# A change to a kernel

A Trainium2 kernel in raw Bass. Each change is traced through the code before it is run; then its result is given, and at the end why.

## The inputs

From the reference program:

~~~python
D_MODEL = 2048
BATCH = 1
SEQ = 512
DEPTH = 1
P_DIM = 256
CONV_CH = 1024
CONV_WIDTH = 31
ATTN_HEADS = 8
ATTN_HEAD_DIM = 64
ATTN_V_DIM = 2 * ATTN_HEAD_DIM
Q_BLOCK = 128
N_BRANCHES = 2
PEER_HEADS = 8
PEER_N_KEYS = 128
PEER_N_EXPERTS = PEER_N_KEYS * PEER_N_KEYS
PEER_KEY_DIM = 256
PEER_HALF = PEER_KEY_DIM // 2
PEER_TOPK = 16
TOKEN_BLOCK = 128
LN_EPS = 1e-5
ALPHA = (2.0 * DEPTH) ** 0.25
BETA = (8.0 * DEPTH) ** -0.25
COL_CONV = 2 * CONV_CH
COL_Q = ATTN_HEADS * 2 * ATTN_HEAD_DIM
COL_K = ATTN_HEADS * 2 * ATTN_HEAD_DIM
COL_V = ATTN_HEADS * ATTN_V_DIM
COL_GATE = N_BRANCHES * D_MODEL
IN_COLS = COL_CONV + COL_Q + COL_K + COL_V + COL_GATE
SPLITS = (COL_CONV, COL_CONV + COL_Q, COL_CONV + COL_Q + COL_K, COL_CONV + COL_Q + COL_K + COL_V)
kernel_name = "hybrid_conv_diffattn_peer_deepnorm"
~~~

The reference program's inputs, by name, type and shape:

~~~text
x: float32 [1, 512, 2048]
p: float32 [1, 1, 512, 256]
w_in: float32 [1, 2048, 9216]
b_gate: float32 [1, 4096]
conv_dw_w: float32 [1, 31, 1, 1024]
conv_dw_b: float32 [1, 1024]
conv_ln_g: float32 [1, 1024]
conv_ln_b: float32 [1, 1024]
conv_w_out: float32 [1, 1024, 2048]
attn_lambda_q1: float32 [1, 64]
attn_lambda_k1: float32 [1, 64]
attn_lambda_q2: float32 [1, 64]
attn_lambda_k2: float32 [1, 64]
attn_subln_g: float32 [1, 128]
attn_w_o: float32 [1, 1024, 2048]
w_out: float32 [1, 2048, 2048]
ln1_g: float32 [1, 2048]
ln1_b: float32 [1, 2048]
peer_w_q: float32 [1, 2048, 2048]
peer_sub_keys: float32 [1, 8, 2, 128, 128]
peer_u: float32 [1, 16384, 2048]
peer_v: float32 [1, 16384, 2048]
ln2_g: float32 [1, 2048]
ln2_b: float32 [1, 2048]
ple_w_proj: float32 [1, 256, 2048]
ple_w_gate: float32 [1, 2048, 2048]
ple_b_gate: float32 [1, 2048]
~~~

## The kernel

This version passes the check below. Parts that the changes do not touch are left out, as marked.

~~~python
from contextlib import ExitStack
import concourse.bass as bass
from concourse import mybir
P = 128
F32 = mybir.dt.float32
F32R = mybir.dt.float32r
U32 = mybir.dt.uint32
ALU = mybir.AluOpType
ACT = mybir.ActivationFunctionType
AX = mybir.AxisListType
D = 2048
T = 512
TT = T // P
KD = D // P
CH = 1024
NH = 8
W = 31
NK = 128
TOPK = 16
PH = 8
ALPHA = 2.0 ** 0.25
LAM0 = 0.2
EPS = 1e-5
# ... lines 24 to 41 left out
NB = B8 + 2 * U8
NU = NB // 2
AHEAD = 4
FIRST_GATE_TAIL = 3 * NH
TD = T - P
NX = 32
TU = TD - NX
NJ = P // NX
NP = PH * TOPK
NRT = 6
PRE = 8
SOFT = 3
POST = PRE + 8 * NRT
RING = 4
NXP = NP // NJ
NUP = NXP + NP
N_TOP, N_REST = 4, 4
NCAND = N_TOP * TOPK + (TOPK - N_TOP) * N_REST
V_ROWS = [(0, 0, 0, 1, 2, 2, 2, 2), (1, 1, 1, 2, 1, 2, 1, 2), (1, 2, 1, 2, 1, 2, 1, 2), (1, 2, 1, 2, 1, 2, 1, 2),
          (1, 1, 1, 2, 1, 1, 1, 2), (1, 2, 1, 2, 1, 2, 1, 2), (1, 1, 1, 1, 0, 0, 0, 0)]
V_EARLY, V_LOOPED, V_EVE, V_LAST = 4, 4, 5, 6
V_PER = sum(V_ROWS[V_LOOPED])
V_START = [sum(sum(r) for r in V_ROWS[:n]) for n in range(V_EARLY + 1)]
V_START += [V_START[V_LOOPED] + 10 * V_PER]
V_START += [V_START[V_EVE] + sum(V_ROWS[V_EVE])]
assert V_START[V_LAST] + sum(V_ROWS[V_LAST]) == NUP
assert V_START[V_LOOPED] % 4 == 0 and 2 * V_PER % 4 == 0 and V_START[V_EARLY - 1] >= NXP
NTG = 24
TILE_DOTS = [j % 4 != 3 for j in range(32)]
POST_DOTS = [j % 5 != 4 and j < 20 for j in range(4 * (64 - POST))]
assert sum(TILE_DOTS) == NTG and NTG * NRT + sum(POST_DOTS) == NUP and NTG % RING == 0
assert NTG < NXP <= 2 * NTG
PUTS = 3 * NP
PUT_ROW = [6 + 150 * j // PUTS for j in range(PUTS)]
SUM_BLOCKS = 200
PUT_HEADS = [(a, h) for h in range(7) for a in (0, 1)]
PUT_HEADS += [(2, 0), (0, 7), (2, 1), (1, 7)] + [(2, h) for h in range(2, 8)]
PUT_ORDER = [(a, h * TOPK + k) for a, h in PUT_HEADS for k in range(TOPK)]
assert sorted(PUT_ORDER) == [(a, n) for a in range(TD // P) for n in range(NP)]
LEAD = 2
DVE_LO = B5 + 4 * PRE
C_BIAS, C_LNG, C_LNB, C_SLOPE, NCPAR = W, W + 1, W + 2, W + 3, W + 5
V_LN1G, V_LN1B, V_LN2G, V_LN2B, V_PLEB, V_BG, V_SUB = 0, 16, 32, 48, 64, 80, 112
NPV = 113
def build(nc, ws, xT, pT, cpar, pvec, lamT, keysT, u_tab, v_tab, out):
    out2 = out.rearrange("b t d -> (b t) d")
    gate_sp = nc.dram_tensor("gate_spill", (2 * KD, P, T), F32).ap()
    eg_sp = nc.dram_tensor("expert_spill", (NK, P, 2, TU), F32).ap()
    eg_flat = eg_sp.rearrange("k p c (t o) -> (k p c t) o", o=1)
    with ExitStack() as ctx:
        def sem(name):
            return ctx.enter_context(nc.semaphore(name))
        KB = 1024
        base = 16512
        size = 212832 - 64
        ctx.enter_context(nc.sbuf_tensor("arena", [P, size // 4], F32))
        def at(name, offset, shape, dt=F32):
            n = 4
            for s in shape[1:]:
                n *= s
            assert offset + n <= size, (name, offset + n, size)
            return nc.alloc_sbuf_tensor_at(name, shape, dt, offset=base + offset)
        o_raw, o_whi, o_wlo, o_ahi, o_alo, o_r, o_s, o_c = [
            k * KB for k in (0, 16, 32, 48, 80, 112, 144, 176)]
# ... lines 106 to 127 left out
        def small(name, shape, dt=F32):
            n = 4
            for s in shape[1:]:
                n *= s
            t = at(name, c[0], shape, dt)
            c[0] += (n + 31) // 32 * 32
            return t
        ident = small("ident", [P, P])
        ones = small("ones", [P, P])
        iota = small("iota", [P, NK])
        par = small("par", [P, NH, NCPAR])
        pv = small("pv", [P, NPV])
        lamv = small("lamv", [64, 4])
        lamp = small("lamp", [64, 2])
        lame = small("lame", [P, 2])
        nlam = small("nlam", [P, 1])
        sub8 = small("sub8", [P, 1])
        eps = small("eps", [P, 1])
        gcol = small("gcol", [P, TD // P])
        sel = small("sel", [P, NX])
        o_phase = c[0]
        glu = small("glu", [P, W - 1 + T])
        sg = small("sg", [P, T])
        sc = small("sc", [P, 2, T])
        aN = small("aN", [P, T])
        cur = small("cur", [P, NCPAR])
        nmx = small("nmx", [P, 2])
        sums = small("sums", [P, 2])
        rcp = small("rcp", [P, 2])
        rl = small("rl", [P, 1])
        ssq = small("ssq", [P, TT])
        rms = small("rms", [P, TT])
        rrms = small("rrms", [P, TT])
        assert c[0] <= o_phase + 12 * KB
        acc = sc[:, 0]
        o_after_ln = o_phase + 12 * KB
# ... lines 164 to 167 left out
        junk = small("junk", [P, P])
        zero = small("zero", [P, TU])
        assert c[0] <= size
        c[0] = o_s
# ... lines 172 to 208 left out
        grcp = small("grcp", [P, TT * PH])
        assert c[0] <= o_s + 16 * KB
        c[0] = o_s + 16 * KB
        know = small("know", [P, 2, TT, PH, TOPK])
        bpos = small("bpos", [P, TT, PH, TOPK], U32)
        pick = small("pick", [P, 2, TT, PH, TOPK])
        gn = small("gn", [P, TT, PH, TOPK])
        pab = small("pab", [P, 4, 2 * NP], U32)
        assert c[0] <= o_c
        c[0] = o_after_ln
        pabf = small("pabf", [P, 4, 2 * NP])
        pij = small("pij", [P, 2, 2 * NP])
        term = small("term", [P, 2, 2 * NP])
        assert c[0] <= o_after_ln + 8 * KB
        c[0] = o_phase
        gd = small("gd", [P, NP])
        idf = small("idf", [P, NP])
        idx = small("idx", [P, NP], U32)
        hd = small("hd", [P, NP])
        xg = small("xg", [P, 2, NXP])
        hx = small("hx", [P, NXP])
        goff = small("goff", [P, TD // P, NP], U32)
        gval = small("gval", [P, TD // P, NP])
        o_route = c[0]
        gflat = small("gflat", [P, TD // P, NP])
        gone = small("gone", [P, TD // P, NP])
        same = small("same", [P, 3, NP])
        xsrc = small("xsrc", [P, 2, NP])
        c[0] = o_route
        hg = small("hg", [P, 2, 2, 2, TU])
        wt = small("wt", [P, 2, TU])
        o_route_end = c[0]
        c[0] = max(c[0], o_after_ln + 8 * KB)
        hst = small("hst", [P, 2, TU])
        msum2 = at("msum2", o_after_ln, [P, T])
        sqo = [sqe, at("sqo1", o_xr, [P, 2, T]), at("sqo2", o_after_ln + 4 * KB, [P, 2, T])]
        sqsum = [at("sqsum0", o_mt, [P, T]), at("sqsum1", o_mt, [P, T]), at("sqsum2", o_after_ln + 2 * KB, [P, T])]
        o_p = c[0]
        c[0] = o_p
        assert c[0] <= size
        c[0] = o_after_ln
        sig = small("sig", [P, 2, T])
        yT = small("yT", [P, 2, T])
        phi = at("phi", c[0], [P, 2, T], F32R)
        yn = small("yn", [P, 2, TT, P])
        assert c[0] >= o_p
        pin = at("pin", c[0], [P, 2, T])
        plo = small("plo", [P, 2, T], F32R)
        assert c[0] <= size
        ps = [ctx.enter_context(nc.psum_tensor(f"bank{i}", [P, T], F32)) for i in range(4)]
        quad = ctx.enter_context(nc.psum_tensor("quad", [P, D], F32))
# ... lines 260 to 293 left out
        evac2 = sem("evac2")
        gl_in = [sem("gl_in0"), sem("gl_in1")]
        mix_ok = sem("mix_ok")
        xr_in = [sem("xr_in0"), sem("xr_in1")]
        res_ok = sem("res_ok")
        keys_in = sem("keys_in")
        evac4 = sem("evac4")
        sc_full = sem("sc_full")
        sc_free = sem("sc_free")
        zero_out = sem("zero_out")
        soft_in = sem("soft_in")
        soft_exp = sem("soft_exp")
        offs_ok = sem("offs_ok")
        sum_ok = sem("sum_ok")
        put = [sem(f"put{a}") for a in range(TD // P)]
        evac5 = sem("evac5")
        gelu_out = [sem("gelu_out0"), sem("gelu_out1")]
        hg_first = [sem(f"hg_first{i}") for i in range(2)]
        hg_in = [sem(f"hg_in{i}") for i in range(2)]
        x1t_full = sem("x1t_full")
        x1e_full = sem("x1e_full")
        x1e_ok = sem("x1e_ok")
        x1t_ok = sem("x1t_ok")
        xsrc_ok = sem("xsrc_ok")
        xg_in = sem("xg_in")
        hx_ok = sem("hx_ok")
        hx_gelu = sem("hx_gelu")
        rows_used = sem("rows_used")
        rows_in = [sem(f"rows_in{i}") for i in range(RING)]
        dots_ok = sem("dots_ok")
        hd_gelu = sem("hd_gelu")
# ... lines 325 to 343 left out
        block = ctx.enter_context(nc.Block())
        @block.sync
        def _(sp):
            def load_unit(u, s):
                nxt = sp.snap(u + 2)
                for half in range(2):
                    sp.wait_ge(lo_done, 2 * u + (half + 1))
                    sp.dma_start(raw[:, s, half], ws[nxt, :, half]).then_inc(raw_in[2 * s + half], 16)
# ... lines 352 to 361 left out
            with sp.Fori(0, NK // 4) as i:
# ... lines 363 to 365 left out
                sp.dma_start(eg_sp[bass.ds(k4, 4), :, 1].rearrange("k p t -> p k t"),
                             zero[:].unsqueeze(1).broadcast_to((P, 4, TU))).then_inc(zero_out, 16)
            with sp.Fori(NK // 4, (U1 + U1T) // 2) as i:
                for s in range(2):
                    load_unit(2 * i + s, s)
            def load_gates(j, s):
                j = sp.snap(j)
                sp.dma_start(gl[:, s, 0], gate_sp[j]).then_inc(gl_in[s], 16)
                sp.dma_start(gl[:, s, 1], gate_sp[j + KD]).then_inc(gl_in[s], 16)
# ... lines 375 to 387 left out
            def load_x(j, s):
                j = sp.snap(j)
                sp.dma_start(xr[:, s], xT[:, j]).then_inc(xr_in[s], 16)
# ... lines 391 to 402 left out
            def expert_loads(first, n):
                with sp.Fori(0, n) as i:
                    for s in range(2):
                        load_unit(2 * i + first + (B4 // 2 + s), s)
            def load_hg(k, s):
                k2 = sp.snap(k * 2)
                sp.dma_start(hg[:, s], eg_sp[bass.ds(k2, 2)].rearrange("k p c t -> p k c t")
                             ).then_inc(hg_in[s], 16)
# ... lines 411 to 415 left out
            def group_loads(g, first=False, hg_pairs=4):
                for k in range(8):
                    if first and k == 1:
                        for s in range(2):
                            sp.wait_ge(gelu_out[s], 16 * U5 // 2)
                    load_unit(g * 8 + (B6 // 2 + k), k % 2)
                    if k % 2 == 1 and k // 2 < hg_pairs:
                        sp.wait_ge(wt_ok, g * 8 + (8 + k + 1))
                        load_hg(sp.snap(g * 4 + (6 + k // 2)), k // 2 % 2)
            group_loads(0, first=True)
            with sp.Fori(1, 14) as g:
                group_loads(g)
            group_loads(14, hg_pairs=2)
            for k in range(8):
                load_unit(B6 // 2 + 15 * 8 + k, k % 2)
            with sp.Fori(0, (U7 + U8) // 2 - 1) as i:
                for s in range(2):
                    load_unit(2 * i + (B7 // 2 + s), s)
            for s in range(2):
                sp.wait_ge(out_done[s], 16 * KD // 2)
        @block.gpsimd
        def _(pool):
            nc.gpsimd.memset(ones[:], 1.0)
            nc.gpsimd.memset(eps[:], EPS)
            nc.gpsimd.memset(zero[:], 0.0)
            nc.gpsimd.iota(gcol[:], [[P, TD // P]], base=TU, channel_multiplier=1,
                           allow_small_or_imprecise_dtypes=True)
            nc.gpsimd.memset(ident[:], 0.0)
            nc.gpsimd.memset(glu[:, 0:W - 1], 0.0)
            nc.gpsimd.iota(iota[:], [[1, NK]], base=0, channel_multiplier=0,
                           allow_small_or_imprecise_dtypes=True)
            nc.gpsimd.iota(nd[:], [[1, T]], base=-(T - P), channel_multiplier=-1,
                           allow_small_or_imprecise_dtypes=True)
            pool.drain()
            nc.gpsimd.affine_select(out=ident[:], in_=ident[:], compare_op=ALU.not_equal, fill=1.0,
                                    base=0, pattern=[[-1, P]], channel_multiplier=1)
            nc.gpsimd.affine_select(out=nd[:], in_=nd[:], compare_op=ALU.is_ge, fill=-1e30,
                                    base=T - P, pattern=[[-1, T]], channel_multiplier=1)
            pool.drain().then_inc(const_ok, 1)
            def lo_part(b, s):
                pool.wait_ge(hi_done, b + 1)
                nc.gpsimd.tensor_tensor(wlo[:, s], raw[:, s // 2, s % 2], whi[:, s].bitcast(F32),
                                        ALU.subtract).then_inc(lo_done, 1)
            def lo_parts(first, n):
                with pool.Fori(0, n // 4) as i:
                    for s in range(4):
                        lo_part(4 * i + (first + s), s)
            def sum_squares(i, n):
                for k in range(1, n, 2):
                    pool.wait_ge(ln[i]["sqr"], k + 1)
                    this = sqo[i][:, k // 2 % 2]
                    if k == 1:
                        ad = nc.gpsimd.tensor_copy(sqsum[i][:], this)
                    else:
                        pool.drain()
                        ad = nc.gpsimd.tensor_tensor(sqsum[i][:], sqsum[i][:], this, ALU.add)
                    ad.then_inc(ln[i]["sqr_sum"], 1)
            def spread_picks():
                pool.wait_ge(xsrc_ok, 1)
                for j in range(NJ):
                    pool.dma_start(xg[j * NX:(j + 1) * NX], xsrc[P - NX:P, :, j * NXP:(j + 1) * NXP]
                                   ).then_inc(xg_in, 16)
            def put_gate(a, n):
                if n == 0:
                    pool.wait_ge(zero_out, 16 * NK // 4)
                if n % TOPK == 0 and n:
                    pool.wait_ge(put[a], 16 * n)
                here = slice(0, min(P, TU - a * P))
                nc.gpsimd.indirect_dma_start(
                    eg_flat, bass.IndirectOffsetOnAxis(ap=goff[here, a, n:n + 1], axis=0),
                    gval[here, a, n:n + 1], None).then_inc(put[a], 16)
            def put_gates(n):
                these = [j for j in range(PUTS) if PUT_ROW[j] == n]
                if these:
                    pool.wait_ge(sum_ok, these[-1] + 1)
                for j in these:
                    put_gate(*PUT_ORDER[j])
            def gather_u():
                for n in range(NUP):
                    if n >= RING:
                        pool.wait_ge(rows_used, n - RING + 1)
                    if n == RING // 2:
                        pool.wait_ge(offs_ok, 1)
                    at_col = xg[:, 0, n:n + 1].bitcast(U32) if n < NXP else idx[:, n - NXP:n - NXP + 1]
                    nc.gpsimd.indirect_dma_start(
                        urows[:, n % RING], None, u_tab,
                        bass.IndirectOffsetOnAxis(ap=at_col, axis=0)).then_inc(rows_in[n % RING], 16)
                    put_gates(n)
            def first_gates():
                for a in range(TD // P):
                    pool.wait_ge(put[a], 16 * NP)
                for s in range(2):
                    pool.wait_ge(gelu_out[s], 16 * 6)
                for n in range(6):
                    if n >= 2:
                        pool.wait_ge(wt_ok, 2 * n - 2)
                    pool.dma_start(hg[:, n % 2], eg_sp[2 * n:2 * n + 2].rearrange("k p c t -> p k c t")
                                   ).then_inc(hg_first[n % 2], 16)
            def gather_v():
                pool.wait_ge(blk_done, B6)
                for n in range(NUP):
                    if n >= RING:
                        pool.wait_ge(rows_used, NUP + n - RING + 1)
                    at_col = xg[:, 0, n:n + 1].bitcast(U32) if n < NXP else idx[:, n - NXP:n - NXP + 1]
                    nc.gpsimd.indirect_dma_start(
                        vrows[:, n % RING], None, v_tab,
                        bass.IndirectOffsetOnAxis(ap=at_col, axis=0)).then_inc(rows_in[n % RING], 16)
            lo_parts(0, B4 + AHEAD)
            sum_squares(1, KD)
            lo_parts(B4 + AHEAD, DVE_LO - B4 - AHEAD)
            spread_picks()
            pool.wait_ge(xg_in, 16 * NJ)
            gather_u()
            first_gates()
            gather_v()
            pool.wait_ge(lo_done, B7)
            lo_parts(B7, AHEAD)
            sum_squares(2, KD)
            lo_parts(B7 + AHEAD, NB - B7 - AHEAD)
        @block.tensor
        def _(pe):
            def three(ps_out, hi, lo, xh, xl, first, last):
                pe.matmul(ps_out, hi, xh, start=first, stop=False)
                pe.matmul(ps_out, hi, xl, start=False, stop=False)
                return pe.matmul(ps_out, lo, xh, start=False, stop=last)
            def one_block(b, s, bank, half, wait_x=None, n=T):
                pe.wait_ge(lo_done, b + 1)
                for k in range(8):
                    kk = 8 * half + k
                    if wait_x is not None:
                        pe.wait_ge(wait_x, kk + 1)
                    t = slice(k * P, (k + 1) * P)
                    mm = three(ps[bank][:, 0:n], whi[:, s, t], wlo[:, s, t], ahi[:, kk, 0:n],
                               alo[:, kk, 0:n], kk == 0, kk == KD - 1)
                mm.then_inc(blk_done, 1)
            def norm_mean(i, total):
                pe.wait_ge(ln[i]["sum"], 1)
                pe.matmul(ps_x[:], ones[:], total[:], start=True, stop=True).then_inc(ln[i]["mean"], 1)
            def first_units(b, wait_x):
                for half in range(2):
                    pe.wait_ge(lo_done, b + half + 3)
                    for k in range(8):
                        pe.wait_ge(wait_x, 8 * half + k + 1)
                        t, kk = slice(k * P, (k + 1) * P), 8 * half + k
                        for u in range(2):
                            w = (b + 2 * u + half) % 4
                            mm = three(ps[u][:], whi[:, w, t], wlo[:, w, t], ahi[:, kk], alo[:, kk], kk == 0, kk == KD - 1)
                            if k == 7 and u == 0:
                                mm.then_inc(blk_done, 1)
                mm.then_inc(blk_done, 2)
            def norm_var(i, n):
                for k in range(0, n, 2):
                    pe.wait_ge(ln[i]["sqr"], k + 1)
                    pe.matmul(ps_o[:], ones[:], sqe[:, k // 2 % 2], start=(k == 0), stop=False
                              ).then_inc(ln[i]["sqr_used"], 1)
                pe.wait_ge(ln[i]["sqr_sum"], n // 2)
                pe.matmul(ps_o[:], ones[:], sqsum[i][:], start=False, stop=True).then_inc(ln[i]["sqr_used"], 1)
            def conv_var():
                pe.wait_ge(ln[0]["sqr_sum"], NH)
                pe.matmul(ps_o[:], ones[:], sqsum[0][:], start=True, stop=True).then_inc(ln[0]["sqr_used"], 1)
            pe.wait_ge(const_ok, 1)
            pe.wait_ge(lam_prod, 1)
            pe.matmul(ps_x[:, 0:2], ones[0:64, :], lamp[:], start=True, stop=True).then_inc(lam_sum, 1)
            def scores(h, b):
                if b == 0:
                    pe.wait_ge(evac1, 8 * h + 4)
                else:
                    pe.wait_ge(s_free, 4 * h + b)
                for m in range(2):
                    r = slice(64 * m, 64 * m + 64)
                    mm = pe.matmul(ps_s[m][:, 0:(b + 1) * P], qT[r, b * P:(b + 1) * P],
                                   kT[r, 0:(b + 1) * P], start=True, stop=True)
                mm.then_inc(s_full, 1)
            def turn_v(h):
                pe.wait_ge(evac1, 8 * h + 5)
                for k in range(TT):
                    mm = pe.transpose(ps_o[:, k * P:(k + 1) * P], vT[:, k * P:(k + 1) * P], ident[:])
                mm.then_inc(vtr_full, 1)
            def turn_a(h, b):
                pe.wait_ge(a_ok, 4 * h + b + 1)
                if b >= 2:
                    pe.wait_ge(aT_ok, 4 * h + b - 1)
                for k in range(b + 1):
                    mm = pe.transpose(ps_t[b % 2][:, k * P:(k + 1) * P], aN[:, k * P:(k + 1) * P], ident[:])
                mm.then_inc(t_full, 1)
            def weigh_v(h, b):
                if b == 0:
                    pe.wait_ge(vn_ok, h + 1)
                pe.wait_ge(aT_ok, 4 * h + b + 1)
                for k in range(b + 1):
                    mm = pe.matmul(ps_o[:, b * P:(b + 1) * P], aT[:, b % 2, k * P:(k + 1) * P],
                                   vn[:, k], start=(k == 0), stop=(k == b))
                if b == TT - 1:
                    mm.then_inc(o_full, 1)
            def turn_o(h):
                pe.wait_ge(on_ok, h + 1)
                for k in range(TT):
                    mm = pe.transpose(ps_x[:, k * P:(k + 1) * P], on[:, k * P:(k + 1) * P], ident[:])
                mm.then_inc(oT_full, 1)
            pe.wait_ge(setup_ok, 1)
            def head(h, first=False):
                for n in range(16):
                    if n % 2 == 0:
                        pe.wait_ge(evac1, 8 * h + n // 2 + 1)
                    one_block(16 * h + n, n % 4, n // 2 % 2, n % 2,
                              wait_x=x_pair if first and n < 2 else None)
                    if n == 4:
                        scores(h, 0)
# ... lines 624 to 659 left out
            def branch_unit(j, s, wait_x=False):
                for half, (xh, xl) in enumerate(((swhi, swlo), (oThi, oTlo))):
                    pe.wait_ge(lo_done, 2 * j + (B2 + half + 1))
                    for k in range(8):
                        if wait_x and half == 0:
                            pe.wait_ge(ln[0]["lo_ok"], k + 1)
                        t = slice(k * P, (k + 1) * P)
                        w = 2 * s + half
                        mm = three(ps[w][:], whi[:, w, t], wlo[:, w, t], xh[:, k], xl[:, k], k == 0, k == 7)
                    mm.then_inc(blk_done, 1)
# ... lines 670 to 677 left out
            def out_unit(j, s, first=False):
                if not first:
                    pe.wait_ge(res_ok, j - 1)
                for half in range(2):
                    one_block(2 * j + (B3 + half), 2 * s + half, s, half,
                              wait_x=mix_ok if first and s == 0 else None)
            pe.wait_ge(evac2, U2)
            out_unit(0, 0, first=True)
# ... lines 686 to 691 left out
            def key_scores(hc, s):
                pe.wait_ge(evac4, hc + 1)
                for a in range(TT):
                    mm = pe.matmul(ps_s[s][:, a * P:(a + 1) * P], qs[:, s, a * P:(a + 1) * P],
                                   keys[:, hc], start=True, stop=True)
                mm.then_inc(sc_full, 1)
            def query_pair(i, second=False):
                for s in range(2):
                    for half in range(2):
                        one_block(4 * i + (B4 + 2 * s + half), 2 * s + half, s, half)
                        if second and s == 0 and half == 0:
                            pe.wait_ge(sc_free, 1)
                            key_scores(0, 0)
                        if half == 0:
                            pe.wait_ge(sc_free, 2 * i + s)
                            key_scores(2 * i + (s - 1), 1 - s)
# ... lines 708 to 714 left out
            def expert_step(i):
                for s in range(2):
                    pe.wait_ge(evac5, i * 2 + (s + 1))
                    for half in range(2):
                        one_block(i * 4 + (B5 + 2 * s + half), 2 * s + half, s, half, n=TU)
# ... lines 720 to 734 left out
            def turn_rows():
                pe.wait_ge(yacc_ok, 1)
                pe.wait_ge(yx_used, 1)
                for q in range(4):
                    for k in range(4):
                        d = slice((4 * q + k) * P, (4 * q + k + 1) * P)
                        mm = pe.transpose(ps[4 + q][:, k * P:(k + 1) * P], yacc[:, d], ident[:])
                mm.then_inc(yacc_full, 1)
# ... lines 743 to 760 left out
            def sum_extra():
                pe.wait_ge(sel_ok, 1)
                pe.wait_ge(yx_ok, 1)
                for k in range(KD):
                    mm = pe.matmul(quad[:, k * NX:(k + 1) * NX], yx[:, k * P:(k + 1) * P], sel[:],
                                   start=True, stop=True)
                mm.then_inc(yx_full, 1)
# ... lines 768 to 775 left out
            def project(b, banks, free):
                pe.wait_ge(lo_done, b + 1)
                for j in range(4):
                    if free[j]:
                        pe.wait_ge(evac7, free[j])
                    for k in range(2):
                        t = slice((2 * j + k) * P, (2 * j + k + 1) * P)
                        mm = three(ps[banks[j]][:], whi[:, b % 4, t], wlo[:, b % 4, t],
                                   phi[:, k], plo[:, k], k == 0, k == 1)
                mm.then_inc(blk_done, 1)
# ... lines 786 to 792 left out
            def turn_y(m, s):
                pe.wait_ge(y_ok, m + 1)
                pe.wait_ge(yn_ok, m + 1)
                for a in range(TT):
                    mm = pe.transpose(ps_t[s][:, a * P:(a + 1) * P], yT[:, s, a * P:(a + 1) * P], ident[:])
                mm.then_inc(yT_full, 1)
            def ple_pair(i, second=False):
                for s in range(2):
                    pe.wait_ge(evac8, 2 * i + (s - 1))
                    for half in range(2):
                        one_block(4 * i + (B8 + 2 * s + half), 2 * s + half, s, half)
                        if second and s == 0:
                            pe.wait_ge(evac7, KD)
                            turn_y(half, half)
                        elif half == 0:
                            turn_y(2 * i + (s - 1), 1 - s)
# ... lines 809 to 817 left out
        def _(act):
            def hi_part(b, s, unit=None):
                nxt = b + AHEAD
                act.wait_ge(blk_done, b + 1)
                act.wait_ge(raw_in[s], unit)
                act.activation(whi[:, s], raw[:, s // 2, s % 2], ACT.Copy).then_inc(hi_done, 1)
            def step(b, s):
                hi_part(b, s, (b - s) * 4 + 32)
            def norm_squares(i, n, src):
                act.activation(std[:, 0:1], eps[:], ACT.Sqrt)
                for k in range(n):
# ... lines 829 to 831 left out
                    elif k >= 4:
                        act.wait_ge(ln[i]["sqr_sum" if k % 2 else "sqr_used"], k // 2 - 1)
                    to = sqe[:, k % 2] if i == 0 else (sqo[i] if k % 2 else sqe)[:, k // 2 % 2]
                    act.activation(to, src[:, k], ACT.Square).then_inc(ln[i]["sqr"], 1)
                act.wait_ge(ln[i]["sqr_used"], 1 if i == 0 else n // 2 + 1)
                act.activation(std[:], ps_o[:], ACT.Sqrt, bias=eps[:], scale=1.0 / (n * P)
                               ).then_inc(ln[i]["std_ok"], 1)
            def norm_affine(i, n, dst, hi, func, gain, bias, between=None):
                for k in range(n):
                    if between is not None:
                        between(k)
                    act.wait_ge(ln[i]["scaled"], k + 1)
                    act.activation(dst[:, k], nrm[:, k % 2], func, bias=bias(k), scale=gain(k)
                                   ).then_inc(ln[i]["affine"], 1)
                    act.drain()
                    act.activation(hi[:, k], dst[:, k], ACT.Copy).then_inc(ln[i]["hi_ok"], 1)
# ... lines 848 to 861 left out
            def softmax_exp(h, b):
                act.wait_ge(max_ok, 4 * h + b + 1)
                n = (b + 1) * P
                for m in range(2):
                    e = act.activation(sc[:, m, 0:n], sc[:, m, 0:n], ACT.Exp, bias=nmx[:, m:m + 1],
                                       accum_out=sums[:, m:m + 1])
                act.drain().then_inc(exp_ok, 1)
            def take_aT(h, b):
                act.wait_ge(t_full, 4 * h + b + 1)
                n = (b + 1) * P
                act.copy(aT[:, b % 2, 0:n], ps_t[b % 2][:, 0:n]).then_inc(aT_ok, 1)
            def take_gate(g, bank, slot):
                act.activation(gout[:, slot], ps[bank][:], ACT.Sigmoid, bias=pv[:, bass.ds(g + V_BG, 1)]
                               ).then_inc(evac1, 1)
                act.drain()
                act.dma_start(gate_sp[g], gout[:, slot]).then_inc(gate_out[slot], 16)
            def take_o(h):
                act.wait_ge(oT_full, h + 1)
                act.activation(oTf[:], ps_x[:], ACT.Copy, scale=sub8[:])
                act.drain()
                act.activation(oThi[:, h], oTf[:], ACT.Copy).then_inc(oT_hi, 1)
# ... lines 883 to 960 left out
            def expert_step(i, first=False):
                for s in range(4):
                    step(i * 4 + (B5 + s), s)
                    if s % 2 == 1:
                        u = s // 2
                        if not first:
                            act.wait_ge(gelu_out[u], i * 16)
                        act.activation(hst[:, u], ps[u][:, 0:TU], ACT.Gelu_apprx_tanh).then_inc(evac5, 1)
                        act.drain()
                        act.dma_start(eg_sp[i * 2 + u, :, 0], hst[:, u]).then_inc(gelu_out[u], 16)
            act.copy(x1e[:, :, TD:T].rearrange("p k (j t) -> p k j t", j=NJ),
                     res[:, :, TU:TD].unsqueeze(2).broadcast_to((P, KD, NJ, NX))).then_inc(x1e_ok, 1)
            expert_step(0, first=True)
            act.wait_ge(x1e_full, 1)
            act.copy(x1e[:, :, TD:T], quad[:].rearrange("p (k d) -> p k d", k=KD)).then_inc(x1e_ok, 1)
            expert_step(1)
            act.wait_ge(x1t_full, 1)
            act.copy(x1t[:, :, TD:T], quad[:].rearrange("p (k d) -> p k d", k=KD)).then_inc(x1t_ok, 1)
            with act.Fori(2, SOFT) as i:
                expert_step(i)
# ... lines 981 to 990 left out
            def cast_weights(g, k, q):
                act.wait_ge(wt_ok, g * 8 + (k + 1))
                act.activation(xwhi[q][:, k], wt[:, k % 2], ACT.Copy).then_inc(cast_ok, 1)
            def value_steps(g, q, last=False):
                for b in range(16):
                    step(g * 16 + (B6 + b), b % 4)
                    if b % 2 == 0 and not last:
                        if b == 0:
                            cast_weights(g + 1, 0, 1 - q)
                        if b < 14:
                            cast_weights(g + 1, b // 2 + 1, 1 - q)
# ... lines 1002 to 1006 left out
            def take_e(n, banks):
                for j in range(4):
                    act.wait_ge(blk_done, (B7 + 1, B7 + 2, B7 + 7, B7 + 8)[n])
                    act.copy(eT[:, 4 * n + j], ps[banks[j]][:]).then_inc(evac7, 1)
# ... lines 1011 to 1017 left out
            def take_y(m, s, first=False):
                act.wait_ge(yT_full, m + 1)
                if not first:
                    act.wait_ge(out_done[s], (m - s) * 8)
                act.copy(yn[:, s].rearrange("p a b -> p (a b)"), ps_t[s][:]).then_inc(yn_ok, 1)
                act.drain()
                act.dma_start(out2.rearrange("(a p) (j d) -> j p a d", p=P, d=P)[m], yn[:, s]
                              ).then_inc(out_done[s], 16)
            def ple_pair(i, first=False, last=False):
                for s in range(4):
# ... lines 1028 to 1035 left out
                    if s % 2 == 1:
                        u = s // 2
                        act.activation(sig[:, u], ps[u][:], ACT.Sigmoid,
                                       bias=pv[:, bass.ds(2 * i + (V_PLEB + u), 1)]).then_inc(evac8, 1)
            for s in range(2):
                if s == 0:
# ... lines 1042 to 1057 left out
        def _(dve):
# ... lines 1059 to 1074 left out
            def attention_weights(h, b):
# ... lines 1076 to 1082 left out
                dve.drain()
                dve.tensor_reduce(nmx[:], sc[:, :, 0:n], AX.X, ALU.max, negate=True).then_inc(max_ok, 1)
                dve.wait_ge(exp_ok, 4 * h + b + 1)
                dve.reciprocal(rcp[:], sums[:])
# ... lines 1087 to 1093 left out
                dve.scalar_tensor_tensor(aN[:, 0:n], sc[:, 0, 0:n], rcp[:, 0:1], sc[:, 1, 0:n],
                                         ALU.mult, ALU.add).then_inc(a_ok, 1)
            def o_low(h):
                dve.wait_ge(oT_hi, h + 1)
                dve.tensor_tensor(oTlo[:, h], oTf[:], oThi[:, h].bitcast(F32), ALU.subtract
                                  ).then_inc(oT_lo, 1)
# ... lines 1100 to 1133 left out
            def norm(i, n, src, after):
                dve.drain().then_inc(ln[i]["sum"], 1)
                dve.wait_ge(ln[i]["mean"], 1)
                for k in range(n):
                    dve.scalar_tensor_tensor(src[:, k], ps_x[:], -1.0 / (n * P), src[:, k],
                                             ALU.mult, ALU.add).then_inc(ln[i]["cent"], 1)
                if i == 0:
                    for k in range(n):
# ... lines 1142 to 1160 left out
            def after_conv(k):
                dve.tensor_tensor(swlo[:, k], conv[:, k], swhi[:, k].bitcast(F32), ALU.subtract
                                  ).then_inc(ln[0]["lo_ok"], 1)
            norm(0, NH, conv, after_conv)
            dve.wait_ge(zero_out, 16 * NK // 4)
            with dve.Fori(0, U2 // 2) as i:
                for s in range(2):
# ... lines 1168 to 1176 left out
                    dve.tensor_tensor(alo[:, 2 * i + s], mt[:], ahi[:, 2 * i + s].bitcast(F32),
                                      ALU.subtract).then_inc(mix_ok, 1)
            def residual_pair(i, first=False):
                for s in range(2):
                    dve.wait_ge(xr_in[s], 16 * i + 16)
                    dve.wait_ge(blk_done, 4 * i + (B3 + 2 * s + 2))
                    dve.scalar_tensor_tensor(res[:, 2 * i + s], xr[:, s], ALPHA, ps[s][:],
                                             ALU.mult, ALU.add).then_inc(res_ok, 1)
                    dve.drain()
                    if first and s == 0:
                        dve.tensor_copy(msum[:], res[:, 0])
                    else:
                        dve.tensor_tensor(msum[:], msum[:], res[:, 2 * i + s], ALU.add)
# ... lines 1190 to 1192 left out
            def after_ln1(k):
                dve.tensor_tensor(alo[:, k], res[:, k], ahi[:, k].bitcast(F32), ALU.subtract
                                  ).then_inc(ln[1]["lo_ok"], 1)
            norm(1, KD, res, after_ln1)
            def best16(vals, idx, a, b, free=None):
                for t in range(TT):
                    dve.max(vals[:, t, 0:8], a[:, t])
# ... lines 1200 to 1212 left out
            def add_pairs(first, n, m):
                at = first * TOPK
                dve.tensor_tensor(cand[:, :, at:at + n * m].rearrange("p t (a b) -> p t a b", a=n),
                                  top[:, 0, :, first:first + n].unsqueeze(3).broadcast_to((P, TT, n, m)),
                                  top[:, 1, :, 0:m].unsqueeze(2).broadcast_to((P, TT, n, m)), ALU.add)
# ... lines 1218 to 1302 left out
            dve.drain()
            dve.tensor_copy(goff[:].rearrange("p a n -> p (a n)"), gflat[:].rearrange("p a n -> p (a n)"))
            dve.drain().then_inc(offs_ok, 1)
            dve.wait_ge(xg_in, 16 * NJ)
            def lo_part(b, s):
                dve.wait_ge(hi_done, b + 1)
                dve.tensor_tensor(wlo[:, s], raw[:, s // 2, s % 2], whi[:, s].bitcast(F32),
                                  ALU.subtract).then_inc(lo_done, 1)
            def dot(n, m, s):
                dve.wait_ge(rows_in[s], 16 * m + 16)
                rows = urows[:, s].rearrange("p (k d) -> p k d", k=KD)
                dve.scalar_tensor_tensor(rows, rows, 1.0, x1t[:, :, TD:T], ALU.mult, ALU.mult,
                                         accum_out=hd[:, bass.ds(n, 1)]).then_inc(rows_used, 1)
            def extra_dot(n):
                dve.wait_ge(rows_in[n % RING], 16 * (n // RING) + 16)
                rows = urows[:, n % RING].rearrange("p (k d) -> p k d", k=KD)
                dve.scalar_tensor_tensor(rows, rows, 1.0, x1e[:, :, TD:T], ALU.mult, ALU.mult,
                                         accum_out=hx[:, n:n + 1]).then_inc(rows_used, 1)
                if n == NXP - 1:
                    dve.drain().then_inc(hx_ok, 1)
            def sum_gate(j):
                a, n = PUT_ORDER[j]
                here = slice(0, n // TOPK * TOPK + TOPK)
                dve.scalar_tensor_tensor(same[:, j % 3, here], gflat[:, a, here], gflat[:, a, n:n + 1], gone[:, a, here],
                                         ALU.is_equal, ALU.mult, accum_out=gval[:, a, n:n + 1]
                                         ).then_inc(sum_ok, 1)
            def sum_gates(block):
                dve.drain()
                for j in range(PUTS * block // SUM_BLOCKS, min(PUTS, PUTS * (block + 1) // SUM_BLOCKS)):
                    sum_gate(j)
            def expert_tile(t, extra=False):
                n = 0
                def next_dot():
                    nonlocal n
                    if extra and NTG * t + n < NXP:
                        extra_dot(NTG * t + n)
                    else:
                        dot(NTG * t + (n - NXP), NTG // RING * t + n // RING, n % RING)
                    n += 1
                for j, with_dot in enumerate(TILE_DOTS):
                    lo_part(32 * t + (DVE_LO + LEAD + j), (j + LEAD) % 4)
                    sum_gates(32 * t + j)
                    if with_dot:
                        next_dot()
# ... lines 1347 to 1367 left out
            def weights_product(g, k, ahead=False):
                s = k // 2 % 2
                dve.drain()
                if ahead:
                    dve.wait_ge(hg_first[s], g * 32 + 16 * (k // 4 + 1))
                else:
                    dve.wait_ge(hg_in[s], g * 32 + 16 * (k // 4 - 2))
                dve.tensor_tensor(wt[:, k % 2], hg[:, s, k % 2, 0], hg[:, s, k % 2, 1], ALU.mult).then_inc(wt_ok, 1)
            def weights_low(g, k, q):
                dve.wait_ge(cast_ok, g * 8 + (k - 7))
                dve.tensor_tensor(xwlo[q][:, k], wt[:, k % 2], xwhi[q][:, k].bitcast(F32), ALU.subtract
                                  ).then_inc(w_ok, 1)
            def weights_here(k):
                weights_product(0, k, ahead=True)
                dve.drain()
                dve.tensor_copy(xwhi[0][:, k], wt[:, k % 2])
                dve.drain()
                dve.tensor_tensor(xwlo[0][:, k], wt[:, k % 2], xwhi[0][:, k].bitcast(F32), ALU.subtract
                                  ).then_inc(w_ok, 1)
            def add_rows(r, m, s):
                dve.drain()
                dve.wait_ge(rows_in[s], 16 * m + (16 + 16 * NUP // RING))
                w = hd[:, bass.ds(r - NXP, 1)]
                dve.scalar_tensor_tensor(yacc[:], vrows[:, s], w, yacc[:], ALU.mult, ALU.add
                                         ).then_inc(rows_used, 1)
            def add_early(r):
                dve.drain()
                dve.wait_ge(rows_in[r % RING], 16 * (r // RING) + (16 + 16 * NUP // RING))
                n, rows = r % NXP, vrows[:, r % RING]
                y, w = (yx, hx[:, n:n + 1]) if r < NXP else (yacc, hd[:, n:n + 1])
                if n == 0:
                    dve.tensor_scalar(y[:], rows, w, None, ALU.mult).then_inc(rows_used, 1)
                else:
                    dve.scalar_tensor_tensor(y[:], rows, w, y[:], ALU.mult, ALU.add).then_inc(rows_used, 1)
                if r == NXP - 1:
                    dve.drain().then_inc(yx_ok, 1)
# ... lines 1404 to 1408 left out
            dve.wait_ge(blk_done, B6)
            dve.tensor_reduce(sel[:], ident[:].rearrange("p (j t) -> p t j", t=NX), AX.X, ALU.add).then_inc(sel_ok, 1)
            dve.wait_ge(hd_gelu, 1)
            dve.tensor_tensor(hd[:], hd[:], gd[:], ALU.mult)
            def add_values(g, q, kind, i=0):
# ... lines 1414 to 1420 left out
                for u in range(8):
# ... lines 1422 to 1460 left out
                    if last and u == 4:
                        dve.wait_ge(p_in, 16)
                        dve.tensor_copy(phi[:], pin[:])
                        dve.drain()
                        dve.tensor_tensor(plo[:], pin[:], phi[:].bitcast(F32), ALU.subtract).then_inc(p_ok, 1)
                    if last and u == 6:
                        dve.wait_ge(yacc_full, 1)
# ... lines 1468 to 1482 left out
            def after_ln2(k):
                dve.tensor_tensor(alo[:, k], res[:, k], ahi[:, k].bitcast(F32), ALU.subtract
                                  ).then_inc(ln[2]["lo_ok"], 1)
            norm(2, KD, res, after_ln2)
            with dve.Fori(0, U8 // 2) as i:
                for s in range(2):
                    dve.wait_ge(evac8, 2 * i + s + 1)
                    dve.tensor_tensor(sig[:, s], sig[:, s], eT[:, 2 * i + s], ALU.mult)
                    dve.drain()
                    dve.tensor_tensor(yT[:, s], sig[:, s], res[:, 2 * i + s], ALU.add).then_inc(y_ok, 1)
def kernel(**inputs):
    import numpy as np
# ... lines 1495 to 1497 left out
    def units(w):
        return w.reshape(2, 8, P, -1, P).transpose(3, 2, 0, 1, 4).reshape(-1, P, 2, 1024)
    win = units(a["w_in"][0])
    conv_v, conv_g = win[0:8], win[8:16]
    q, k, v, gates = win[16:24], win[24:32], win[32:40], win[40:72]
# ... lines 1503 to 1514 left out
    def chunks(x):
        return x.reshape(-1, P).T
# ... lines 1517 to 1535 left out
    args = [nc.dram_tensor(n, x.shape, F32, kind="ExternalInput").ap() for n, x in arrays.items()]
    args.append(nc.dram_tensor("y", (1, T, D), F32, kind="ExternalOutput").ap())
# ... lines 1538 to 1541 left out
~~~

## The check

Each version is built for the chip and then run in the instruction-level simulator with its race detector on. The run must end, and the outputs must be finite and agree with the reference within bounds. A version can fail by a data race, a semaphore race, a deadlock, NaN or inf, wrong values, a read of memory that it has not written, or a refusal by the build. The simulator fills memory that was never written with NaN and refuses most reads of bytes that still belong to an earlier tile.

## Change 1, to the kernel above

~~~diff
--- before.py
+++ after.py
@@ -71,13 +71,20 @@
 POST_DOTS = [j % 5 != 4 and j < 20 for j in range(4 * (64 - POST))]
 assert sum(TILE_DOTS) == NTG and NTG * NRT + sum(POST_DOTS) == NUP and NTG % RING == 0
 assert NTG < NXP <= 2 * NTG
-PUTS = 3 * NP
+LAST = TD // P - 1
+LANES = TU - LAST * P
+MOVES = LANES // NX
+NPL = NP * LANES // P
+assert LANES % NX == 0 and NP - NPL == NX and LANES + NX == P
+SUM_HEADS = [(a, h) for h in range(PH) for a in range(LAST + 1)]
+SUM_ORDER = [(a, h * TOPK + k) for a, h in SUM_HEADS for k in range(TOPK)]
+SUMS = len(SUM_ORDER)
+SUM_BLOCKS = 150
+PUT_ORDER = [(a, n) for a, n in SUM_ORDER if a < LAST] + [(LAST, n) for n in range(NPL)]
+PUTS = len(PUT_ORDER)
+PUT_SUM = [SUMS if a == LAST else SUM_ORDER.index((a, n)) + 1 for a, n in PUT_ORDER]
+TILE_PUTS = [NP] * LAST + [NPL]
 PUT_ROW = [6 + 150 * j // PUTS for j in range(PUTS)]
-SUM_BLOCKS = 200
-PUT_HEADS = [(a, h) for h in range(7) for a in (0, 1)]
-PUT_HEADS += [(2, 0), (0, 7), (2, 1), (1, 7)] + [(2, h) for h in range(2, 8)]
-PUT_ORDER = [(a, h * TOPK + k) for a, h in PUT_HEADS for k in range(TOPK)]
-assert sorted(PUT_ORDER) == [(a, n) for a in range(TD // P) for n in range(NP)]
 LEAD = 2
 DVE_LO = B5 + 4 * PRE
 C_BIAS, C_LNG, C_LNB, C_SLOPE, NCPAR = W, W + 1, W + 2, W + 3, W + 5
@@ -227,8 +234,10 @@
         hd = small("hd", [P, NP])
         xg = small("xg", [P, 2, NXP])
         hx = small("hx", [P, NXP])
+        o_gates = c[0]
         goff = small("goff", [P, TD // P, NP], U32)
         gval = small("gval", [P, TD // P, NP])
+        gates = at("gates", o_gates, [P, 2, TD // P, NP])
         o_route = c[0]
         gflat = small("gflat", [P, TD // P, NP])
         gone = small("gone", [P, TD // P, NP])
@@ -306,6 +315,7 @@
         offs_ok = sem("offs_ok")
         sum_ok = sem("sum_ok")
         put = [sem(f"put{a}") for a in range(TD // P)]
+        packed = sem("packed")
         evac5 = sem("evac5")
         gelu_out = [sem("gelu_out0"), sem("gelu_out1")]
         hg_first = [sem(f"hg_first{i}") for i in range(2)]
@@ -478,17 +488,23 @@
             def put_gate(a, n):
                 if n == 0:
                     pool.wait_ge(zero_out, 16 * NK // 4)
-                if n % TOPK == 0 and n:
+                if n % TOPK == 0 and n and a < LAST:
                     pool.wait_ge(put[a], 16 * n)
-                here = slice(0, min(P, TU - a * P))
                 nc.gpsimd.indirect_dma_start(
-                    eg_flat, bass.IndirectOffsetOnAxis(ap=goff[here, a, n:n + 1], axis=0),
-                    gval[here, a, n:n + 1], None).then_inc(put[a], 16)
+                    eg_flat, bass.IndirectOffsetOnAxis(ap=goff[:, a, n:n + 1], axis=0),
+                    gval[:, a, n:n + 1], None).then_inc(put[a], 16)
+            def pack_last():
+                for r in range(MOVES):
+                    pool.dma_start(gates[LANES:P, :, LAST, r * NX:(r + 1) * NX],
+                                   gates[r * NX:(r + 1) * NX, :, LAST, NPL:NP]).then_inc(packed, 16)
+                pool.wait_ge(packed, 16 * MOVES)
             def put_gates(n):
                 these = [j for j in range(PUTS) if PUT_ROW[j] == n]
                 if these:
-                    pool.wait_ge(sum_ok, these[-1] + 1)
+                    pool.wait_ge(sum_ok, max(PUT_SUM[j] for j in these))
                 for j in these:
+                    if PUT_ORDER[j] == (LAST, 0):
+                        pack_last()
                     put_gate(*PUT_ORDER[j])
             def gather_u():
                 for n in range(NUP):
@@ -503,7 +519,7 @@
                     put_gates(n)
             def first_gates():
                 for a in range(TD // P):
-                    pool.wait_ge(put[a], 16 * NP)
+                    pool.wait_ge(put[a], 16 * TILE_PUTS[a])
                 for s in range(2):
                     pool.wait_ge(gelu_out[s], 16 * 6)
                 for n in range(6):
@@ -1321,14 +1337,14 @@
                 if n == NXP - 1:
                     dve.drain().then_inc(hx_ok, 1)
             def sum_gate(j):
-                a, n = PUT_ORDER[j]
-                here = slice(0, n // TOPK * TOPK + TOPK)
+                a, n = SUM_ORDER[j]
+                here = slice(0, NP if a == LAST else n // TOPK * TOPK + TOPK)
                 dve.scalar_tensor_tensor(same[:, j % 3, here], gflat[:, a, here], gflat[:, a, n:n + 1], gone[:, a, here],
                                          ALU.is_equal, ALU.mult, accum_out=gval[:, a, n:n + 1]
                                          ).then_inc(sum_ok, 1)
             def sum_gates(block):
                 dve.drain()
-                for j in range(PUTS * block // SUM_BLOCKS, min(PUTS, PUTS * (block + 1) // SUM_BLOCKS)):
+                for j in range(SUMS * block // SUM_BLOCKS, min(SUMS, SUMS * (block + 1) // SUM_BLOCKS)):
                     sum_gate(j)
             def expert_tile(t, extra=False):
                 n = 0
~~~

### Trace

1. Hunks in order.
- Constants: LAST = 384//128 - 1 = 2; LANES = 352 - 256 = 96; MOVES = 3; NPL = 96; NP - NPL = 32. SUMS = 384, SUM_BLOCKS 200 to 150, PUTS = 256 + 96 = 352, new PUT_SUM, TILE_PUTS = [128, 128, 96].
- `gates`: a float32 view at `o_gates` over `goff` and `gval`.
- Semaphore `packed`.
- `put_gate`: full 128 lanes, no head wait for tile 2. `pack_last`: three Pool DMAs. `put_gates`: the wait uses PUT_SUM.
- `first_gates`: waits for 16 * TILE_PUTS[a].
- `sum_gate` / `sum_gates`: SUM_ORDER, full-width sums for tile 2, a new pace.

2. Does the view match the two tensors? `goff` has 3*128*4 = 1536 bytes per partition, a multiple of 32, so `small` adds no padding and `gval` begins 1536 bytes on. `gates[:, 0]` is `goff` and `gates[:, 1]` is `gval`. `at` leaves `c[0]` alone, so `o_route` stays put and no space is added. The dtype differs from U32 only in name; both sides of the DMA are F32, so it copies bytes without a cast.

3. Who writes the bytes that `pack_last` moves? `goff` is filled by `dve.tensor_copy(goff...)` before `dve.drain().then_inc(offs_ok, 1)`. Pool takes `pool.wait_ge(offs_ok, 1)` at row 2, and the first put is at row 6. `gval` is written by all 384 `sum_gate` calls on all partitions. PUT_SUM for tile 2 is 384, and that wait precedes `pack_last()`. Both sources and the overwritten destinations are finished.

4. Do the moves overlap? Move r reads partitions 32r..32r+31, tile 2, columns 96..127, and writes partitions 96..127, columns 32r..32r+31. For r = 0, 1, 2 sources cover partitions 0..95 and destinations partitions 96..127, in disjoint columns. Shapes are [32, 2, 32] on both sides, with partitions in dim 0. Outstanding puts read tiles 0 and 1 only. `pool.wait_ge(packed, 48)` follows all three increments of 16, and the Trainium skill's DMA page makes the full count the sign that data landed.

5. Are the overwritten lanes needed? Partitions 96..127 of tile 2 are tokens 352..383, the NX extra ones. The old put left them out with `here`, and `spread_picks` takes them from `xsrc`, a different tensor. Columns 96..127 are not put after packing. Picks put: lanes 0..95 in columns 0..95 directly, and 96 tokens times 32 picks through 32 lanes times 96 columns. All 96*128 = 12288 = 96*128 descriptors are covered once.

6. Does a moved pick still hit its token? `gcol` is iota with base TU and a partition multiplier, so the flat offset contains the token. Moving offset and value together keeps the address. `eg_flat` indexes ((k*P+p)*2+c)*TU+t, and base TU picks c = 1.

7. Are repeated experts right? Different heads of one token may choose the same expert. In tiles 0 and 1 a sum spans the heads up to its own, and `pool.wait_ge(put[a], 16 * n)` orders heads, so the fullest sum lands last. In tile 2 that wait is gone, and column n now mixes heads. But `here = slice(0, NP ...)` makes each repeated entry sum the same masked 128 elements in the same order, giving identical bits. The DMA page warns that duplicates in one scatter each write, with one landing; here any winner holds the full plain value. There is no accumulate.

8. Is that a reported race? Two tile-2 puts can write one DRAM element unordered. The passing code already leaves scatters whose operand is all of `eg_flat` unordered against each other inside a head and against ACT's stores to `eg_sp[..., 0]`, so whole-operand tracking cannot be what flags them. A tracker of actual indices could still see repeated addresses. The bytes are equal, so the value is closed; the detector's treatment stays a residual risk.

9. Sum pacing. Block b runs 384*b//150 to 384*(b+1)//150: block 0 does j = 0, 1; block 1 does 2, 3, 4; block 149 ends at 384. At most three per block use distinct `same[:, j % 3]` slots, and `dve.drain()` separates blocks. Six tiles give 192 blocks, so all sums end within them; block 150 starts at 384 and is empty. Tile 2 sums begin at j = 32 and read all columns of `gflat` and `gone`. `gflat` is complete by the copy into `goff`; the writer of `gone` is in left-out lines before this phase.

10. Deadlock? Pool at row n has issued rows 0..n and waits for S sums, while DVE may first need dots. First trip: j = 0 at row 6 needs S = 1, block 0, no dots. Rows at 6 hold j = 0, 1, 2, S = 3, block 1, one dot. j = 31: row 19, S = 32, block 12, 9 dots. j = 239 at row 107: S = 352, block 137, 96+7 = 103 dots. j = 255: row 114, S = 368, block 143, 96+12 = 108 dots, with 115 rows issued. Tile 2 starts at j = 256, row 115: S = 384, block 149, 96+16 = 112 dots, with 116 rows issued. DVE reaches each. The final put is row 6+149 = 155, below NUP = 160.

11. Semaphore counts. PUT_SUM is nondecreasing and `sum_ok` comes only from in-order DVE sums. `put[0]` and `put[1]` reach 2048 and `put[2]` reaches 96*16 = 1536, which `first_gates` waits for. Intermediate put waits remain only for tiles 0 and 1, each after exactly n issued puts, so no later put can fill them.

12. Overlay: `hg` reuses `gflat`'s bytes. `first_gates` loads it only after `put[2]` is full, which is behind `sum_ok` 384, so the last reads of `gflat` and `gone` are done. The removed head waits for tile 2 protected nothing in SBUF, since `goff` and `gval` are not rewritten after packing.

13. Weighing: layout, coverage, values, progress and final waits close. The riskiest new access is the unordered repeated DRAM write of tile 2; the full-width `here` in `sum_gate` makes the writes equal, and `pool.wait_ge(put[a], 16 * TILE_PUTS[a])` orders them before reads. The forecast is a pass, with a data race report on those equal writes as the main alternative.

Verdict before the run: it passes the check (chance of passing: 77 in 100).

### Result

The version read memory that it had not written, or went out of bounds.

~~~text
RuntimeError: Attempt to read data for sbuf tensor gates_144 (id: 102) accessed memory that's potentially conflicting with
  - goff_142 (line 110, 
~~~

## Trying a fix

The message refuses a read through `gates_144` (id 102) because its bytes conflict with `goff_142`; "line 110" belongs to `goff_142`, and the text is cut after it. The change allocates `gates` with `at` at `o_gates`, over the 1536 bytes of `goff` and the 1536 of `gval`. DVE fills those bytes as `goff` and `gval`, never as `gates`. The first read through `gates` is the source of the first DMA in `pack_last`. Equal addresses are not enough: the bytes still belong to the tensors that wrote them. The moved results would also be read back under the other names. A repair must write, move and read under one tensor. Moving each tensor by its own DMAs does so without recasting any operand; `gates` has no other printed use.

~~~diff
--- before.py
+++ after.py
@@ -235,8 +235,6 @@
         xg = small("xg", [P, 2, NXP])
         hx = small("hx", [P, NXP])
-        o_gates = c[0]
         goff = small("goff", [P, TD // P, NP], U32)
         gval = small("gval", [P, TD // P, NP])
-        gates = at("gates", o_gates, [P, 2, TD // P, NP])
         o_route = c[0]
         gflat = small("gflat", [P, TD // P, NP])
@@ -496,7 +494,8 @@
             def pack_last():
                 for r in range(MOVES):
-                    pool.dma_start(gates[LANES:P, :, LAST, r * NX:(r + 1) * NX],
-                                   gates[r * NX:(r + 1) * NX, :, LAST, NPL:NP]).then_inc(packed, 16)
-                pool.wait_ge(packed, 16 * MOVES)
+                    for t in (goff, gval):
+                        pool.dma_start(t[LANES:P, LAST, r * NX:(r + 1) * NX],
+                                       t[r * NX:(r + 1) * NX, LAST, NPL:NP]).then_inc(packed, 16)
+                pool.wait_ge(packed, 2 * 16 * MOVES)
             def put_gates(n):
                 these = [j for j in range(PUTS) if PUT_ROW[j] == n]
~~~

Each DMA now reads and writes one tensor, with [32, 32] shapes and equal dtypes, so no second name covers the bytes. Six moves give 96, and `pool.wait_ge(packed, 2 * 16 * MOVES)` waits for all of them. The allocation cursor never moved for `gates`, so the space total stays. The main remaining risk is one the first fault hid: unordered tile 2 scatters may write equal values to one `eg_flat` element, and the detector may report that. A pass is still the likelier outcome. Chance of passing: 77 in 100.

The patched version failed with a data race.

~~~text
RaceCondition: Single-core race (core 0)
WRITE(expert_spill) without proper synchronization with prior op WRITE(expert_spill) that updates put2 to 128, but this WRITE only waited on put2 >= 0. Both are SDMA packets (numbered per (queue, engine) ring, over the whole run, in the order their producers registered them): prior is packet #392 on SWDGE queue 0 (qPoolDynamic) engine 5; current is packet #397 on SWDGE queue 0 (qPoolDynamic) engine 13: different SDMA engines of one queue, and nothing but a waited semaphore orders packets across engines. Remedy: wait the earlier DMA's semaphore before issuing the later one, or keep every packet [cut]
[cut]
~~~

### A second try, on top of the first

The alias fault is gone and a second one, which it hid, now shows. A WRITE of `expert_spill` meets the prior put that raised `put2` to 128, the eighth tile 2 put, n = 7, and waited only for 0; its text is cut. The change keeps head waits only for `a < LAST`, so tile 2 puts are unordered. After `pack_last`, lane 96 + p of put n carries token 32r + p, r = n // 32, with a pick of head 6 or 7. Every other put sends a pick of that token from heads 0 to 5 through its direct lane. Different heads may choose one expert, so any two puts may share an element; engines 5 and 13 do not order them. Equal values satisfy no detector. Head waits alone leave such pairs unordered, so each put must wait for all before it.

~~~diff
--- before.py
+++ after.py
@@ -487,5 +487,5 @@
                 if n == 0:
                     pool.wait_ge(zero_out, 16 * NK // 4)
-                if n % TOPK == 0 and n and a < LAST:
+                if n and (n % TOPK == 0 or a == LAST):
                     pool.wait_ge(put[a], 16 * n)
                 nc.gpsimd.indirect_dma_start(
~~~

Every tile 2 put now waits for `put[a]` at 16 * n, exactly the n puts already issued, so the counts close and no deadlock arises. The packing and all 352 puts stay. One risk remains: a packed lane and the direct lane of the same token may name one expert inside a single put, where no wait can stand. The bytes are equal, and such a pair needs one matching column of 96, so a report is unlikely. Chance of passing: 77 in 100.

The patched version passed the check.

The first repair, run alone, got past the alias message and met the race; with both repairs the check passes. The patched version was not run on a chip. The new waits cure the race between tile 2 puts, giving up their overlap. They are not the only cure, as "each put must wait" claims: distinct addresses would also serve. "Equal values satisfy no detector" goes beyond one report. The second try's "token 32r + p" is the token's lane in tile 2; the token itself is 256 + 32r + p. One put may still name an element twice, and the pass does not rule that out for other inputs.

## Why change 1 failed

Two rules decide the runs. The first is the checker's, from the check's description: most reads must go through the tensor that last wrote the bytes. Before the change, `goff` and `gval` were written and read under their own names only.

The second: two DMA writes of one element must be ordered, and across engines, as the message puts it, by a waited semaphore. The Trainium skill's DMA page says that nothing orders DMAs across the 16 engines, and that within one queue of one engine a later descriptor's completion does not show that an earlier write has finished. Before the change, the wait for `16 * n` at each head ordered picks of different heads, and a put carried one head only.

A chip would not be harmed by the alias: addresses match, `offs_ok` and `sum_ok` at 384 order the writes before the moves, and the wait on `packed` orders the moves before the tile 2 scatters. Nor should the unordered writes change a value there, since full-width sums give repeated entries the same bits. Chip behaviour was not run.

The trace in hindsight. Step 2 went wrong. It closed the view on addresses: "`gates[:, 0]` is `goff` and `gates[:, 1]` is `gval`", and assumed that equal addresses make equal ownership. Step 3 called the sources "finished" without noting that the read goes through another allocation. Step 13 then counted the layout as closed.

Steps 7 and 8 named the second fault. Step 7 saw that a column mixes heads once the head wait is gone, and step 8 that a tracker of actual indices could see the repeated address. The second run reported such a race. The weighing gave the equal bytes too much credit: they settle the value, not the order. Step 7 could also have drawn from its mixed column that one put may now name an element twice, where no wait can help.

Step 10 also miscounts. Row 19 holds j = 31 and j = 32, and j = 32 is `(0, 16)`, whose sum count is 49, so the wait is for 49 and not 32. DVE reaches it in block 19 after 15 dots, with 20 rows issued, so progress still holds.

To carry over. When a change lays a new SBUF allocation over live tensors, check under which allocation each byte was last written before each read, in both directions; matching offsets and semaphores do not satisfy a checker that tracks ownership. When it drops a wait between scatters that may repeat an address, equal bytes settle the value but not the race.
